# Per-token norm factors spread over the partitions by TensorE transposes instead of a VectorE diagonal and a ones-matmul

A Trainium2 kernel in raw Bass, reviewed for correctness before it was run.

## The reference

~~~python
import jax
import jax.numpy as jnp
from jax import lax
import numpy as np
D_MODEL = 1024
BATCH = 1
SEQ = 256
DEPTH = 2
DEC_BATCH = 8
DEC_SEQ = 16
PAST_LEN = 512
CHUNK = 64
N_MIXERS = 2
N_GLA = (DEPTH + 1) // 2
N_SGU = DEPTH // 2
GLA_HEADS = 4
GLA_KEY = D_MODEL // 2
GLA_VAL = D_MODEL
GLA_DK = GLA_KEY // GLA_HEADS
GLA_DV = GLA_VAL // GLA_HEADS
GLA_GATE_RANK = 16
GLA_TAU = 16.0
GLA_IN = 2 * GLA_KEY + 2 * GLA_VAL + GLA_GATE_RANK
SGU_CHUNK = 128
SGU_GROUPS = 4
SGU_HALF = 3 * D_MODEL
SGU_GROUP_DIM = SGU_HALF // SGU_GROUPS
D_FF = 4 * D_MODEL
NORM_EPS = 1e-6
LN_EPS = 1e-5
kernel_name = "gla_sgu_macaron_stream_step"
def rms_norm(x, g):
    xf = x.astype(jnp.float32)
    y = xf * lax.rsqrt(jnp.mean(xf * xf, axis=-1, keepdims=True) + NORM_EPS)
    return (y * g.astype(jnp.float32)).astype(x.dtype)
def layer_norm(x, g, b):
    xf = x.astype(jnp.float32)
    mu = jnp.mean(xf, axis=-1, keepdims=True)
    xc = xf - mu
    y = xc * lax.rsqrt(jnp.mean(xc * xc, axis=-1, keepdims=True) + LN_EPS)
    return (y * g.astype(jnp.float32) + b.astype(jnp.float32)).astype(x.dtype)
def swiglu_ffn(x, w_gate, w_up, w_down):
    return (jax.nn.silu(x @ w_gate) * (x @ w_up)) @ w_down
def gla_chunk(S, chunk):
    q, k, v, g = chunk
    b = jnp.cumsum(g, axis=1)
    b_last = b[:, -1]
    qf = q.astype(jnp.float32)
    kf = k.astype(jnp.float32)
    vf = v.astype(jnp.float32)
    qg = qf * jnp.exp(b)
    kg = kf * jnp.exp(-b)
    kd = kf * jnp.exp(b_last[:, None] - b)
    L = q.shape[1]
    mask = jnp.tril(jnp.ones((L, L), dtype=bool))
    A = jnp.where(mask, jnp.einsum('bthd,bshd->bhts', qg, kg), 0.0)
    o = jnp.einsum('bhts,bshv->bthv', A, vf) + jnp.einsum('bthd,bhdv->bthv', qg, S)
    S_new = jnp.exp(b_last)[..., None] * S + jnp.einsum('bshd,bshv->bhdv', kd, vf)
    return S_new, o
def gla_mixer(x, S0, w_in, w_gate2, b_gate, g_norm, w_out):
    B, T, _ = x.shape
    L = min(T, CHUNK)
    N = T // L
    h = x @ w_in
    q, k, v, r, zg = jnp.split(
        h, [GLA_KEY, 2 * GLA_KEY, 2 * GLA_KEY + GLA_VAL, 2 * GLA_KEY + 2 * GLA_VAL], axis=-1)
    g = jax.nn.log_sigmoid((zg @ w_gate2 + b_gate).astype(jnp.float32)) / GLA_TAU
    q = q * (GLA_DK ** -0.5)
    def heads(t, d):
        return jnp.moveaxis(t.reshape(B, N, L, GLA_HEADS, d), 1, 0)
    S, o = lax.scan(gla_chunk, S0.astype(jnp.float32),
                    (heads(q, GLA_DK), heads(k, GLA_DK), heads(v, GLA_DV), heads(g, GLA_DK)))
    o = jnp.moveaxis(o, 0, 1).reshape(B, T, GLA_HEADS, GLA_DV)
    o = rms_norm(o, g_norm).astype(x.dtype).reshape(B, T, GLA_VAL)
    y = (o * jax.nn.silu(r)) @ w_out
    return y, S
def sgu_mixer(x, w_in, b_in, ln_g, ln_b, w_s, b_s, w_out):
    B, T, _ = x.shape
    L = min(T, SGU_CHUNK)
    N = T // L
    z = jax.nn.gelu(x @ w_in + b_in, approximate=False)
    u, v = jnp.split(z, 2, axis=-1)
    v = layer_norm(v, ln_g, ln_b)
    w = jnp.tril(w_s[:, :L, :L])
    vg = v.reshape(B, N, L, SGU_GROUPS, SGU_GROUP_DIM)
    mixed = jnp.einsum('gts,bnsgc->bntgc', w, vg) + b_s[:, :L].T[:, :, None]
    y = (u * mixed.reshape(B, T, SGU_HALF)) @ w_out
    return y, v
def setup_inputs(seed: int = 0) -> dict:
    key = jax.random.key(seed)
    ks = jax.random.split(key, 24)
    D = D_MODEL
    def nrm(k, shape, scale):
        return jax.random.normal(k, shape, jnp.float32) * scale
    return {
        "x_prompt": nrm(ks[0], (BATCH, SEQ, D), 1.0),
        "x_sample": nrm(ks[1], (DEC_BATCH, DEC_SEQ, D), 1.0),
        "state_gla": nrm(ks[2], (N_GLA, DEC_BATCH, GLA_HEADS, GLA_DK, GLA_DV), 1.0),
        "norm_pre": 1.0 + nrm(ks[3], (DEPTH, 3, D), 0.05),
        "norm_post": 1.0 + nrm(ks[4], (DEPTH, 3, D), 0.05),
        "ffn_w_gate": nrm(ks[5], (DEPTH, 2, D, D_FF), D ** -0.5),
        "ffn_w_up": nrm(ks[6], (DEPTH, 2, D, D_FF), D ** -0.5),
        "ffn_w_down": nrm(ks[7], (DEPTH, 2, D_FF, D), D_FF ** -0.5),
        "gla_w_in": nrm(ks[8], (N_GLA, D, GLA_IN), D ** -0.5),
        "gla_w_gate2": nrm(ks[9], (N_GLA, GLA_GATE_RANK, GLA_KEY), GLA_GATE_RANK ** -0.5),
        "gla_b_gate": nrm(ks[10], (N_GLA, GLA_KEY), 0.1),
        "gla_norm": 1.0 + nrm(ks[11], (N_GLA, GLA_DV), 0.05),
        "gla_w_out": nrm(ks[12], (N_GLA, GLA_VAL, D), GLA_VAL ** -0.5),
        "sgu_w_in": nrm(ks[13], (N_SGU, D, 2 * SGU_HALF), D ** -0.5),
        "sgu_b_in": nrm(ks[14], (N_SGU, 2 * SGU_HALF), 0.02),
        "sgu_ln_g": 1.0 + nrm(ks[15], (N_SGU, SGU_HALF), 0.05),
        "sgu_ln_b": nrm(ks[16], (N_SGU, SGU_HALF), 0.02),
        "sgu_w_s": nrm(ks[17], (N_SGU, SGU_GROUPS, SGU_CHUNK, SGU_CHUNK), SGU_CHUNK ** -0.5),
        "sgu_b_s": 1.0 + nrm(ks[18], (N_SGU, SGU_GROUPS, SGU_CHUNK), 0.05),
        "sgu_w_out": nrm(ks[19], (N_SGU, SGU_HALF, D), SGU_HALF ** -0.5),
    }
def reference(x_prompt, x_sample, state_gla, norm_pre, norm_post, ffn_w_gate, ffn_w_up,
              ffn_w_down, gla_w_in, gla_w_gate2, gla_b_gate, gla_norm, gla_w_out,
              sgu_w_in, sgu_b_in, sgu_ln_g, sgu_ln_b, sgu_w_s, sgu_b_s, sgu_w_out):
    def block(x, s0, i):
        j = i // N_MIXERS
        h = swiglu_ffn(rms_norm(x, norm_pre[i, 0]), ffn_w_gate[i, 0], ffn_w_up[i, 0], ffn_w_down[i, 0])
        x = x + 0.5 * rms_norm(h, norm_post[i, 0])
        hn = rms_norm(x, norm_pre[i, 1])
        if i % N_MIXERS == 0:
            h, st = gla_mixer(hn, s0, gla_w_in[j], gla_w_gate2[j], gla_b_gate[j], gla_norm[j], gla_w_out[j])
        else:
            h, st = sgu_mixer(hn, sgu_w_in[j], sgu_b_in[j], sgu_ln_g[j], sgu_ln_b[j],
                              sgu_w_s[j], sgu_b_s[j], sgu_w_out[j])
        x = x + rms_norm(h, norm_post[i, 1])
        h = swiglu_ffn(rms_norm(x, norm_pre[i, 2]), ffn_w_gate[i, 1], ffn_w_up[i, 1], ffn_w_down[i, 1])
        x = x + 0.5 * rms_norm(h, norm_post[i, 2])
        return x, st
    xp, xs = x_prompt, x_sample
    gla_p, gla_s, sgu_s = [], [], []
    for i in range(DEPTH):
        j = i // N_MIXERS
        if i % N_MIXERS == 0:
            s0_p = jnp.zeros((xp.shape[0], GLA_HEADS, GLA_DK, GLA_DV), jnp.float32)
            xp, sp = block(xp, s0_p, i)
            xs, ss = block(xs, state_gla[j], i)
            gla_p.append(sp.astype(x_prompt.dtype))
            gla_s.append(ss.astype(x_sample.dtype))
        else:
            xp, _ = block(xp, None, i)
            xs, vs = block(xs, None, i)
            sgu_s.append(vs)
    gla_state_prompt = jnp.stack(gla_p)
    gla_state_sample = jnp.stack(gla_s)
    sgu_v_sample = jnp.stack(sgu_s)
    return (xp, xs, gla_state_prompt, gla_state_sample, sgu_v_sample)
_drawn_inputs = setup_inputs
def setup_inputs(seed=0):
    import zlib
    import numpy as np
    out = dict(_drawn_inputs(seed))
    spreads = {}
    factors = {'sgu_ln_b': 2.861, 'sgu_b_s': 2.933}
    for name, (base, spread) in spreads.items():
        noise = np.random.default_rng([zlib.crc32(name.encode()), seed]).standard_normal(out[name].shape)
        drawn = base * np.exp(spread * noise) if base else spread * noise
        out[name] = jnp.asarray(drawn.astype(out[name].dtype))
    for name, factor in factors.items():
        out[name] = (out[name] * factor).astype(out[name].dtype)
    return out
~~~

## The kernel before

This version passed the check below.

Parts that the change does not touch are left out, as marked.

~~~python
from contextlib import ExitStack
import concourse.bass as bass
from concourse import mybir
F32 = mybir.dt.float32
F32R = mybir.dt.float32r
U32 = mybir.dt.uint32
ALU = mybir.AluOpType
ACT = mybir.ActivationFunctionType
P = 128
WIDE = 256
KT = 8
BANK = 512
RMS_EPS = 1e-6
def build_trunk(nc, a, outs, plan):
    seq, D = a["x_prompt"].shape[1:]
    dec_batch, dec_seq = a["x_sample"].shape[:2]
    NP = seq // P
    NT = NP + 1
    TOK = NT * P
    DK = D // P
    FF = a["ffn_w_gate"].shape[-1]
    FK = FF // P
    assert dec_batch * dec_seq == P and DK == KT and TOK <= BANK
    FFN_CHUNKS = 2 * FF // WIDE + FF // (P * KT) * (D // WIDE)
    DOWN_STEPS = FK // KT
    QUARTERS = D // WIDE
    HEADS, DH, DV = a["state_gla"].shape[2:]
    VT = DV // P
    RANK = a["gla_w_gate2"].shape[1]
    GLA_TAU = 16.0
    GCH = 64
    assert DH == P and DV == WIDE and HEADS * DV == D and dec_seq <= GCH
    Q_CHUNKS = HEADS * DH // WIDE
    V_TILE = 4 * Q_CHUNKS
    R_TILE = V_TILE + HEADS * NT
    R_AT = 2 * Q_CHUNKS + HEADS
    OUT_AT = R_AT + HEADS
    DEC_BANKS = (3, 7, 2, 3)
    GLA_CHUNKS = OUT_AT + QUARTERS
    HALF = a["sgu_ln_g"].shape[1]
    SPATIAL = a["sgu_w_s"].shape[1]
    LN_EPS = 1e-5
    V_CHUNKS = HALF // WIDE
    SGU_STEPS = HALF // (P * KT)
    SGU_CHUNKS = 2 * V_CHUNKS + SGU_STEPS * QUARTERS
    U_TILE = NT * V_CHUNKS
    SGU_OUT_TILE = U_TILE + HALF // P
    PER_SET = KT * P // WIDE
# ... lines 49 to 58 left out
    CHUNKS = chunk0[-1]
# ... lines 60 to 63 left out
    with ExitStack() as ctx:
        def sb(name, shape, dt=F32):
            return ctx.enter_context(nc.sbuf_tensor(name + "_sb", shape, dt))
        def shared(*wanted):
            with ExitStack() as scope:
                return [scope.enter_context(nc.sbuf_tensor(name + "_sb", shape, dt))
                        for name, shape, dt in wanted]
        def sem(name):
            return ctx.enter_context(nc.semaphore(name))
# ... lines 73 to 81 left out
        x = sb("x", [P, DK, TOK])
        xhi = sb("xhi", [P, DK, TOK], F32R)
        xlo = sb("xlo", [P, DK, TOK], F32R)
        yg = sb("yg", [P, DK, TOK])
        raw = sb("raw", [P, 2, KT, WIDE])
        whi = sb("whi", [P, 2, KT, WIDE], F32R)
        wlo = sb("wlo", [P, 2, KT, WIDE], F32R)
        sq = sb("sq", [P, 2, TOK])
        acc = sb("acc", [P, TOK])
        diag = acc
        r_pre = sb("r_pre", [P, TOK])
        minus_half = sb("minus_half", [P, 1])
        mean_sq = sb("mean_sq", [P, NT])
        rstd = sb("rstd", [P, 2, NT])
        hhi, hlo, h_gate, h_up = shared(
            ("hhi", [P, FK, TOK], F32R), ("hlo", [P, FK, TOK], F32R),
            ("h_gate", [P, 2, TOK], F32), ("h_up", [P, 2, TOK], F32))
        (v_rows, qk, k_dec, s0, v_pair, log_g, e_neg, e_pos, olo, k_rows, scores, s_prompt, ot, z_rows, z_cols,
         wz, w_gate2, wz_hi, wz_lo) = shared(
# ... lines 101 to 131 left out
        NEXT = 2
        y_rows, = shared(("y_rows", [P, NT, D], F32))
        x_rows = yg[:, :, :].rearrange("p k t -> p (k t)").rearrange("p (n d) -> p n d", n=NT)
        banks = [ctx.enter_context(nc.psum_tensor(f"bank{i}", [P, BANK], F32)) for i in range(8)]
        proj = banks[:4]
        NPROJ = len(proj)
# ... lines 138 to 156 left out
        x_acc_pool = sem("x_acc_pool")
        y_sq = sem("y_sq")
        y_gain = sem("y_gain")
        y_acc = sem("y_acc")
        y_scaled = sem("y_scaled")
        y_scaled_pool = sem("y_scaled_pool")
        sums_ready = sem("sums_ready")
        mean_ready = sem("mean_ready")
        rstd_ready = sem("rstd_ready")
        diag_ready = sem("diag_ready")
        factor_ready = sem("factor_ready")
        pre_read = sem("pre_read")
        post_read = sem("post_read")
        silu_ready = sem("silu_ready")
        prod_ready = sem("prod_ready")
        h_hi = sem("h_hi")
        h_lo = sem("h_lo")
        gla_in = sem("gla_in")
        s0_in = [sem(f"s0_in{i}") for i in range(2)]
# ... lines 176 to 251 left out
        def _(sp):
            def by_k(w):
                return w.rearrange("(k p) c -> p k c", p=P)
            sp.dma_start(raw[:, 0], by_k(a["ffn_w_gate"][0, 0])[:, :, 0:WIDE]).then_inc(landed[0], 16)
            sp.dma_start(ident_tri[:, :, :], a["ident_tri"]).then_inc(const_in, 16)
            for i, half in enumerate((slice(0, D // 2), slice(D // 2, D))):
                sp.dma_start(x_rows[:, 0:NP, half], xp[:, :, half]).then_inc(x_in[i], 16)
# ... lines 259 to 314 left out
        def _(act):
# ... lines 316 to 373 left out
            for b, (kind, layer, which) in enumerate(plan):
# ... lines 375 to 400 left out
                if kind == "gla":
                    def tile_cols(buf, t):
                        return buf[:, :, t * P:(t + 1) * P]
                    act.wait_ge(gla_in, 48)
# ... lines 405 to 490 left out
        def _(dve):
# ... lines 492 to 495 left out
            def lo_x(b, k):
                dve.wait_ge(x_hi, DK * b + k + 1)
                dve.scalar_tensor_tensor(xlo[:, k, :], x[:, k, :], gain(g_pre, b, k), xhi[:, k, :].bitcast(F32),
                                         ALU.mult, ALU.subtract).then_inc(x_lo, 1)
            def split_next(n):
                dve.wait_ge(w_hi, n + 1)
                dve.tensor_tensor(next_lo[:, :, :], raw[:, 1], next_hi[:, :, :].bitcast(F32), ALU.subtract)\
                   .then_inc(w_lo, 1)
            def mean(s, features, scale=1.0):
                dve.wait_ge(sums_ready, s + 1)
                dve.tensor_scalar(mean_sq[:, :], stat[:, TOK:TOK + NT], 1 / (features * scale ** 2),
                                  RMS_EPS / scale ** 2, ALU.mult, ALU.add).then_inc(mean_ready, 1)
            def spread(s, buf):
                dve.wait_ge(rstd_ready, s + 1)
                dve.tensor_tensor(diag[:, :].rearrange("p (t f) -> p t f", t=NT),
                                  ident_tri[:, 0:1, :].to_broadcast([P, NT, P]),
                                  rstd[:, buf, :].to_broadcast([P, NT, P]), ALU.mult).then_inc(diag_ready, 1)
            def pre_acc(b):
                dve.wait_ge(x_sq, DK * (b + 1))
                dve.tensor_tensor(yg[:, 4:6, :], yg[:, 4:6, :], yg[:, 6:8, :], ALU.add).then_inc(x_acc, 1)
                dve.wait_ge(x_acc_pool, 2 * (b + 1))
                dve.wait_ge(x_acc, 3 * b + 1)
                dve.tensor_tensor(yg[:, 4:6, :], yg[:, 4:6, :], yg[:, 0:3:2, :], ALU.add).then_inc(x_acc, 1)
                dve.wait_ge(x_acc, 3 * b + 2)
                dve.tensor_tensor(yg[:, 4, :], yg[:, 4, :], yg[:, 5, :], ALU.add).then_inc(x_acc, 1)
            def output(b, n1, steps, started=False):
                if b > 0:
                    dve.wait_ge(y_scaled_pool, (DK - 2) * b)
                dve.memset(acc[:, :], 0.0).then_inc(y_acc, 1)
                for q in range(QUARTERS):
                    for step in range(steps):
# ... lines 527 to 532 left out
                    for j in range(2):
# ... lines 534 to 537 left out
                        dve.wait_ge(y_acc, DK * b + 1 + m)
                        dve.tensor_tensor(acc[:, :], acc[:, :], sq[:, j, :], ALU.add).then_inc(y_acc, 1)
            dve.memset(ones[:, :], 1.0).then_inc(consts_ready, 1)
            split_chunk(0, 0)
            dve.wait_ge(const_in, 32)
# ... lines 543 to 549 left out
            for b, (kind, layer, which) in enumerate(plan):
                n0, T0, last = chunk0[b], tile0[b], b == len(plan) - 1
                if kind == "ffn":
                    f0 = ff0[b]
                    def gate(it, first):
                        dve.wait_ge(w_used, n0 + 2 * it + 1)
                        for j in range(2):
                            if not first:
# ... lines 558 to 560 left out
                    def product(it, first):
                        T, f = T0 + 4 * it + 2, f0 + 2 * it
                        dve.wait_ge(w_used, n0 + 2 * it + 2)
                        for j in range(2):
                            if not first:
                                dve.wait_ge(h_lo, f + j - 1)
                            dve.tensor_tensor(h_up[:, j, :], proj[2 + j][:, 0:TOK], r_pre[:, :], ALU.mult)\
                               .then_inc(tile_out, 1)
                        for j in range(2):
                            dve.wait_ge(tile_out, T + j + 1)
                            dve.wait_ge(silu_ready, f + j + 1)
                            dve.tensor_tensor(h_up[:, j, :], h_up[:, j, :], h_gate[:, j, :], ALU.mult)\
                               .then_inc(prod_ready, 1)
                    pre_acc(b)
                    mean(stat0[b], D)
                    spread(stat0[b], 0)
                    split_chunk(n0 + 2, 0)
                    dve.wait_ge(pre_read, b + 1)
                    gate(0, b == 0)
                    product(0, b == 0)
                    split_chunk(n0 + 3, 1)
                    gate(1, False)
                    split_chunk(n0 + 4, 0)
                    with dve.Fori(2, FF // WIDE) as it:
                        product(it - 1, False)
# ... lines 586 to 589 left out
                    output(b, n0 + 2 * FF // WIDE, DOWN_STEPS)
                if kind == "gla":
                    dve.wait_ge(small_in, 64)
                    dve.memset(scores[:, :], 0.0).then_inc(scores_out, 1)
                    dve.wait_ge(wz_split, 1)
                    dve.tensor_tensor(wz_lo[:, :, :], wz[:, :, :], wz_hi[:, :, :].bitcast(F32), ALU.subtract)\
                       .then_inc(wz_split, 1)
                    pre_acc(b)
                    mean(stat0[b], D)
                    spread(stat0[b], 0)
                    dve.wait_ge(z_mm, 1)
                    for t in range(NT):
                        dve.tensor_scalar(z_rows[:, t, :], banks[7][:, t * RANK:(t + 1) * RANK], rstd[:, 0, t:t + 1],
                                          None, ALU.mult).then_inc(z_evac, 1)
                    split_chunk(n0 + 2, 0)
                    dve.wait_ge(pre_read, b + 1)
                    def evac_qk(i):
                        dve.wait_ge(w_used, n0 + i + 1)
                        which_qk, at = divmod(i, Q_CHUNKS)
                        for j in range(2):
# ... lines 610 to 612 left out
                    def evac_v(h):
                        dve.wait_ge(w_used, n0 + 2 * Q_CHUNKS + h + 1)
                        for t in range(NT):
                            dve.tensor_scalar(v_rows[:, t, h * DV:(h + 1) * DV], proj[(NT * h + t) % NPROJ][:, 0:DV],
                                              rstd[:, 0, t:t + 1], None, ALU.mult).then_inc(tile_out, 1)
                    evac_qk(0)
                    split_chunk(n0 + 3, 1)
# ... lines 620 to 655 left out
                    def gate_o(h):
                        dve.wait_ge(factor_ready, stat0[b] + 2 + h)
                        dve.wait_ge(o_out, VT * (h + 1))
                        dve.wait_ge(r_silu_done, VT * (h + 1))
# ... lines 660 to 662 left out
                        for i in range(VT):
                            dve.wait_ge(o_scaled, VT * h + i + 1)
                            dve.tensor_tensor(ot[:, i, :], ot[:, i, :], r_silu[:, VT * h + i, :], ALU.mult)\
                               .then_inc(o_gated, 1)
                        for i in range(VT):
                            dve.wait_ge(o_hi, VT * h + i + 1)
                            dve.tensor_tensor(olo[:, VT * h + i, :], ot[:, i, :], ohi[:, VT * h + i, :].bitcast(F32),
                                              ALU.subtract).then_inc(o_lo, 1)
                    for h in range(HEADS):
                        if h > 0:
                            spread(stat0[b] + h, 1)
                        dve.wait_ge(scores_mm, h + 1)
                        if h == 0:
                            dve.wait_ge(scores_out, 1)
                        for t in range(NT):
                            cols = slice(t * P, (t + 1) * P)
                            dve.copy_predicated(scores[:, cols], tri_tok[t].bitcast(U32), banks[2][:, cols])\
                               .then_inc(scores_out, 1)
                        dve.wait_ge(tile_out, T0 + R_TILE)
                        for i in range(2):
                            dve.tensor_scalar(v_pair[:, i, :], v_rows[:, NP, h * DV:(h + 1) * DV],
                                              pair_mask[:, i:i + 1], None, ALU.mult).then_inc(vp_done, 1)
                        for c in range(seq // GCH):
                            product = banks[7 if c % 2 == 0 else 2][:, c // 2 * DV:(c // 2 + 1) * DV]
# ... lines 687 to 691 left out
                            else:
                                dve.wait_ge(s_done, seq // GCH * h + c)
                                dve.scalar_tensor_tensor(s_prompt[:, c, :], s_prompt[:, c - 1, :],
                                                         e_pos[:, h, (c + 1) * GCH - 1:(c + 1) * GCH], product,
                                                         ALU.mult, ALU.add).then_inc(s_done, 1)
                        split_chunk(n0 + R_AT + h + 1, (h + 1) % 2)
                        if h > 0:
                            gate_o(h - 1)
                        dve.wait_ge(o_sq, VT * (h + 1))
                        dve.tensor_tensor(acc[:, :], sq[:, 0, :], sq[:, 1, :], ALU.add).then_inc(o_acc, 1)
                        for c in range(dec_batch):
                            dve.wait_ge(dec_mm, dec_batch // 2 * h + c // 2 + 1)
                            last_token = seq + (c + 1) * dec_seq - 1
                            state = s0[:, h % 2, c, :]
                            dve.scalar_tensor_tensor(state, state, e_pos[:, h, last_token:last_token + 1],
                                                     banks[DEC_BANKS[c // 2]][:, c % 2 * DV:(c % 2 + 1) * DV],
                                                     ALU.mult, ALU.add).then_inc(dec_done, 1)
                        mean(stat0[b] + 1 + h, DV)
                        dve.wait_ge(w_used, n0 + R_AT + h + 1)
                        for i in range(VT):
                            dve.tensor_tensor(r_silu[:, VT * h + i, :], proj[i][:, 0:TOK], r_pre[:, :], ALU.mult)\
                               .then_inc(tile_out, 1)
                    spread(stat0[b] + HEADS, 1)
                    split_chunk(n0 + OUT_AT + 1, 1)
                    gate_o(HEADS - 1)
                    output(b, n0 + OUT_AT, 1, started=True)
                if kind == "sgu":
                    def v_evac(i):
                        dve.wait_ge(rows_in[i % 2], 16 * (i // 2 + 1))
                        dve.wait_ge(w_used, n0 + i + 1)
                        for t in range(NT):
                            bank = banks[4 + t] if i == 1 and t > 0 else proj[(NT * i + t) % NPROJ]
                            dve.scalar_tensor_tensor(v_at(i, t), bank[:, 0:WIDE],
                                                     rstd[:, 0, t:t + 1], feat_rows[:, i % 2, 0, :],
                                                     ALU.mult, ALU.add).then_inc(tile_out, 1)
                    def v_stats(i):
                        for t in range(NT):
                            dve.wait_ge(v_act, NT * i + t + 1)
                            dve.bn_stats(ln_stats[:, t, i, :], v_at(i, t)).then_inc(v_stat, 1)
                    def normalise(i):
                        for t in range(NT):
                            dve.tensor_scalar(v_at(i, t), v_at(i, t), ln_mean_var[:, t, 0:1], ln_rstd[:, t:t + 1],
                                              ALU.subtract, ALU.mult).then_inc(ln_norm, 1)
                    def u_product(i):
                        for j in range(2):
                            dve.wait_ge(u_act, 2 * i + j + 1)
                            dve.wait_ge(mix_out, 4 * i + 2 * j + 2)
                            dve.tensor_tensor(u_tile[:, j, :], u_tile[:, j, :], mixed[:, j, :], ALU.mult)\
                               .then_inc(u_prod, 1)
                    pre_acc(b)
                    split_chunk(n0 + 2, 0)
                    mean(stat0[b], D)
                    spread(stat0[b], 0)
                    v_evac(0)
                    for i in range(1, V_CHUNKS):
                        if i > 1:
                            split_chunk(n0 + i + 1, (i + 1) % 2)
                        v_evac(i)
                        if i == 3:
                            dve.wait_ge(ws_mm, 1)
                            for w, mask in enumerate((ident_tri[:, 1:2, :], ident_tri[:, 3:4, :])):
                                dve.tensor_tensor(w_turned[:, w], banks[5 + w][:, :].rearrange("p (g t) -> p g t", g=SPATIAL),
                                                  mask.to_broadcast([P, SPATIAL, P]), ALU.mult).then_inc(ws_done, 1)
                        v_stats(i - 1)
                    v_stats(V_CHUNKS - 1)
# ... lines 757 to 765 left out
                    for i in range(V_CHUNKS):
# ... lines 767 to 774 left out
                        for j in range(2):
                            g = (2 * i + j) * SPATIAL // (HALF // P)
                            for at, size, span in ((0, seq, P), (seq, P, dec_seq)):
                                cut = lambda buf: buf.rearrange("p (c l) -> p c l", l=span)
                                dve.tensor_tensor(cut(mixed[:, j, at:at + size]), cut(banks[5 + j][:, at:at + size]),
                                                  b_spatial[:, g:g + 1, 0:span].to_broadcast([P, size // span, span]),
                                                  ALU.add).then_inc(mix_out, 1)
                        dve.wait_ge(w_used, n0 + V_CHUNKS + i + 1)
                        for j in range(2):
                            if i > 0:
# ... lines 785 to 791 left out
                if last:
                    dve.wait_ge(rstd_ready, s + 1)
                    dve.wait_ge(x_rows_out, 2 * NT)
                    for half in range(2):
                        dve.wait_ge(turned, 3 + half)
                        for t in range(NT):
                            rows = y_rows[:, t, half * BANK:(half + 1) * BANK]
                            dve.scalar_tensor_tensor(rows, (row_banks, proj)[half][t][:, :], rstd[:, 1, t:t + 1], rows,
                                                     ALU.mult, ALU.add).then_inc(y_ready, 1)
                    continue
                spread(s, 1)
                dve.wait_ge(factor_ready, s + 1)
                dve.tensor_tensor(yg[:, 0, :], yg[:, 0, :], stat[:, 0:TOK], ALU.mult).then_inc(y_scaled, 1)
                for k in range(DK):
                    if k < 2:
                        dve.wait_ge(y_scaled, 2 * b + k + 1)
                    else:
                        dve.wait_ge(y_scaled_pool, (DK - 2) * b + k - 1)
                    dve.tensor_tensor(x[:, k, :], x[:, k, :], yg[:, k, :], ALU.add).then_inc(x_new, 1)
                    if k == 0:
                        dve.wait_ge(post_read, b + 1)
                        dve.tensor_tensor(yg[:, 1, :], yg[:, 1, :], acc[:, :], ALU.mult).then_inc(y_scaled, 1)
                    if k != 1:
                        lo_x(b + 1, max(k - 1, 0))
                lo_x(b + 1, DK - 1)
        @block.gpsimd
        def _(pool):
            def power(s, buf):
                pool.wait_ge(mean_ready, s + 1)
                pool.tensor_tensor(rstd[:, buf, :], mean_sq[:, :], minus_half[:, :].to_broadcast([P, NT]), ALU.pow)\
                    .then_inc(rstd_ready, 1)
            def pre_acc(b):
                for k in (0, 2):
# ... lines 825 to 829 left out
            for b, (kind, layer, which) in enumerate(plan):
# ... lines 831 to 845 left out
                if kind == "sgu":
                    j = layer // 2
                    def load_bias(i):
                        pool.dma_start(feat_rows[:, i % 2, 0, :], a["sgu_b_in"][j:j + 1, HALF + i * WIDE:
                                       HALF + (i + 1) * WIDE].to_broadcast([P, WIDE])).then_inc(rows_in[i % 2], 16)
                    pool.wait_ge(x_new, DK * b + 1)
                    load_bias(0)
# ... lines 853 to 856 left out
                    pool.dma_start(b_spatial[:, :, :].rearrange("p g t -> p (g t)"), a["sgu_b_s"][j:j + 1].rearrange(
                        "a g t -> a (g t)").to_broadcast([P, SPATIAL * P])).then_inc(ws_in, 16)
                    pool.wait_ge(ws_zero, 1)
                    for c in range(dec_batch):
# ... lines 861 to 886 left out
                if kind == "sgu":
                    def load_ln(i):
                        for which_row, name in enumerate(("sgu_ln_g", "sgu_ln_b")):
                            pool.dma_start(feat_rows[:, i % 2, which_row, :], a[name][j:j + 1, i * WIDE:(i + 1) * WIDE]
                                           .to_broadcast([P, WIDE])).then_inc(rows_in[i % 2], 16)
                    def affine(i):
                        at = i % PER_SET * WIDE
# ... lines 894 to 938 left out
                for k in range(2, DK):
                    pool.tensor_tensor(yg[:, k, :], yg[:, k, :], acc[:, :], ALU.mult).then_inc(y_scaled_pool, 1)
        @block.tensor
        def _(pe):
# ... lines 943 to 949 left out
                for t in range(NT):
                    mm = pe.matmul(stat[:, TOK + t:TOK + t + 1], part[:, t * P:(t + 1) * P], ones[:, 0:1],
                                   start=t == 0, stop=last is None, skip_group_check=True)
                if last is not None:
                    pe.wait_ge(y_sq, ready)
                    for t in range(NT):
                        mm = pe.matmul(stat[:, TOK + t:TOK + t + 1], last[:, t * P:(t + 1) * P], ones[:, 0:1],
                                       start=False, stop=t == NT - 1, skip_group_check=True)
                mm.then_inc(sums_ready, 1)
            def factors(s):
                pe.wait_ge(diag_ready, s + 1)
                pe.matmul(stat[:, 0:TOK], ones[:, :], diag[:, :], start=True, stop=True).then_inc(factor_ready, 1)
            def multiply_rows(out, slot, k, t, start, stop):
                cols = slice(t * P, (t + 1) * P)
                w_hi_part, w_lo_part = weights[slot]
                pe.matmul(out, xhi[:, k, cols], w_hi_part[:, k, :], start=start, stop=False)
                pe.matmul(out, xhi[:, k, cols], w_lo_part[:, k, :], start=False, stop=False)
                return pe.matmul(out, xlo[:, k, cols], w_hi_part[:, k, :], start=False, stop=stop)
            def first_chunk(b):
                pe.wait_ge(w_lo, chunk0[b] + 1)
                if b > 0:
                    pe.wait_ge(tile_out, tile0[b])
                for k in range(KT):
                    pe.wait_ge(x_hi, DK * b + k + 1)
                    for lo_ready in (False, True):
                        if lo_ready:
                            pe.wait_ge(x_lo, DK * b + k + 1)
                        for j in range(NT if plan[b][0] == "sgu" else 2):
# ... lines 978 to 990 left out
                            for i, (stationary, moving) in enumerate(passes):
                                mm = pe.matmul(out, stationary, moving, start=k == 0 and not lo_ready and i == 0,
                                               stop=k == KT - 1 and lo_ready)
                mm.then_inc(w_used, 1)
            def pre_sums(b):
                pe.wait_ge(x_acc, 3 * (b + 1))
                if b > 0:
                    pe.wait_ge(post_read, b)
                sums(yg[:, 4, :])
            def tile(bank, slot, j, midway=None):
                for k in range(KT):
                    if midway and k == KT // 2:
# ... lines 1003 to 1009 left out
                                          src[:, half * DK // 2 + k, t * P:(t + 1) * P], ident)
                mm.then_inc(turned, 1)
            def output(b, n1, T1, steps, rhs, in_order=False):
                def group(q, parity):
                    if in_order and q == 0:
                        pe.wait_ge(tile_out, T1)
                        pe.wait_ge(w_lo, n1 + 1)
                        for k in range(KT):
                            if k == KT // 2:
                                factors(stat0[b] + HEADS)
                            pe.wait_ge(rhs(0)[2], k + 1)
                            for j in range(2):
                                mm = multiply(proj[j][:, 0:TOK], 0, k, j, rhs(0)[0][:, k, :], rhs(0)[1][:, k, :],
                                              k == 0, k == KT - 1)
                                if k == KT - 1:
                                    mm.then_inc((y_first, w_used)[j], 1)
                        return
                    pe.wait_ge(tile_out, T1 + 2 * q - 2)
                    for step in range(steps):
# ... lines 1029 to 1033 left out
                        for j in range(2):
# ... lines 1035 to 1039 left out
                            if j == 0 and step == steps - 1:
                                mm.then_inc(y_first, 1)
                        mm.then_inc(w_used, 1)
                        if (b, q) == (len(plan) - 1, QUARTERS - 1) and step < 3:
                            if step > 0:
                                pe.wait_ge(x_rows_out, NT * step)
                            turn((x, x, yg)[step], step % 2, row_banks)
                pairs_of_groups(pe, group, in_order or b == len(plan) - 1)
                pe.wait_ge(y_acc, DK * (b + 1))
                pe.wait_ge(pre_read, b + 1)
                if kind == "gla":
                    pe.wait_ge(o_scaled, HEADS * VT)
                sums(acc, sq[:, 1, :], DK * (b + 1))
                if b + 1 < len(plan):
                    factors(stat0[b + 1] - 1)
                else:
                    pe.wait_ge(tile_out, tile0[b + 1])
                    turn(yg, 1, proj)
            pe.wait_ge(const_in, 32)
            pe.wait_ge(consts_ready, 2)
            for k in range(DK):
                if k % (DK // 2) == 0:
                    pe.wait_ge(x_in[2 * k // DK], 32)
                if k >= len(free_banks):
# ... lines 1064 to 1066 left out
                                        ident)
                last.then_inc(xt_ready, 1)
            for b, (kind, layer, which) in enumerate(plan):
                n0, T0 = chunk0[b], tile0[b]
                first_chunk(b)
                if kind == "ffn":
                    pe.wait_ge(w_lo, n0 + 2)
                    tile(2, NEXT, 0)
                    pre_sums(b)
                    tile(3, NEXT, 1, lambda: factors(stat0[b])).then_inc(w_used, 1)
                    with pe.Fori(1, FF // WIDE) as it:
                        for slot in range(2):
                            pe.wait_ge(w_lo, n0 + 2 * it + slot + 1)
                            pe.wait_ge(tile_out, T0 + 4 * it + 2 * slot - 2)
                            tile(2 * slot, slot, 0)
                            tile(2 * slot + 1, slot, 1).then_inc(w_used, 1)
                    output(b, n0 + 2 * FF // WIDE, T0 + 2 * FK, DOWN_STEPS,
                           lambda step: (hhi[:, KT * step:KT * (step + 1), :], hlo[:, KT * step:KT * (step + 1), :],
                                         h_lo, ff0[b] + KT * (step + 1)))
                if kind == "gla":
# ... lines 1087 to 1097 left out
                    def v_chunk(h, after_first=None):
                        i = 2 * Q_CHUNKS + h
                        pe.wait_ge(w_lo, n0 + i + 1)
                        for t in range(NT):
                            T = T0 + V_TILE + NT * h + t
                            pe.wait_ge(tile_out, T - NPROJ + 1)
                            out = proj[(NT * h + t) % NPROJ][:, 0:DV]
                            for k in range(KT):
                                mm = multiply_rows(out, i % 2, k, t, k == 0, k == KT - 1)
                            if t == 0 and after_first:
                                after_first()
                        mm.then_inc(w_used, 1)
                    pe.wait_ge(w_lo, n0 + 2)
                    tile(2, NEXT, 0)
                    pre_sums(b)
                    tile(3, NEXT, 1, lambda: factors(stat0[b])).then_inc(w_used, 1)
                    pe.wait_ge(z_evac, NT)
                    for t in range(NT):
                        mm = pe.matmul(banks[6][0:RANK, t * P:(t + 1) * P], z_rows[:, t, :], ident,
                                       start=True, stop=True)
                    mm.then_inc(z_mm, 1)
                    pe.wait_ge(w_lo, n0 + 3)
                    pe.wait_ge(tile_out, T0 + 2)
                    x_tile(2, 0)
                    pe.wait_ge(z_turned, 2)
# ... lines 1123 to 1126 left out
                    mm.then_inc(z_mm, 1)
                    x_tile(2, 1).then_inc(w_used, 1)
                    pe.wait_ge(w_lo, n0 + 4)
                    pe.wait_ge(tile_out, T0 + 4)
                    x_tile(3, 0)
                    x_tile(3, 1).then_inc(w_used, 1)
                    v_chunk(0)
                    def cumulate():
# ... lines 1135 to 1143 left out
                    for h in range(HEADS):
# ... lines 1145 to 1155 left out
                            pe.wait_ge(k_decayed, h + 1)
                            for t in range(NT):
                                cols = slice(t * P, (t + 1) * P)
                                mm = pe.transpose(banks[3][:, cols], k_dec[:, h, cols], ident)
                            mm.then_inc(k_turned, 1)
                        pe.wait_ge(w_lo, n0 + R_AT + h + 1)
                        pe.wait_ge(tile_out, T0 + R_TILE + VT * h - (1 if h > 0 else NT))
                        x_tile(R_AT + h, 0, scores_and_keys)
                        if h > 0:
                            factors(s - 1)
                        pe.wait_ge(k_out, h + 1)
                        pe.wait_ge(scores_out, 1 + NT * (h + 1))
                        for c in (0, 2, 1, 3):
                            rows, t = slice(c % 2 * GCH, (c % 2 + 1) * GCH), c // 2
                            mm = pe.matmul(banks[7 if c % 2 == 0 else 2][:, t * DV:(t + 1) * DV],
                                           k_rows[rows, t * P:(t + 1) * P], v_h[rows, t, :], start=True, stop=True)
                            if t == 1:
                                mm.then_inc(kv_mm, 1)
                        if h > 0:
# ... lines 1175 to 1187 left out
                        def states():
# ... lines 1189 to 1208 left out
                            sums(acc)
                        x_tile(R_AT + h, 1, states).then_inc(w_used, 1)
                    output(b, n0 + OUT_AT, T0 + R_TILE + HEADS * VT, 1, lambda step: (ohi, olo, o_lo, 0), True)
                if kind == "sgu":
# ... lines 1213 to 1220 left out
                        return mm
                    for i in range(1, 4):
                        pe.wait_ge(w_lo, n0 + i + 1)
                        for t in range(NT):
                            mm = v_tile(i, i, t)
                            if i == 1 and t == 0:
                                pre_sums(b)
                        mm.then_inc(w_used, 1)
                        if i == 1:
                            factors(stat0[b])
                        if i == 3:
                            pe.wait_ge(tile_out, T0 + 2 * NT)
                            pe.wait_ge(ws_in, 16 * (dec_batch + 2))
                            for which_w in range(2):
                                for g in range(SPATIAL):
                                    mm = pe.transpose(banks[5 + which_w][:, g * P:(g + 1) * P],
                                                      w_rows[:, which_w, g, :], ident)
                            mm.then_inc(ws_mm, 1)
                    with pe.Fori(1, V_CHUNKS // 4) as it:
                        for c in range(4):
                            pe.wait_ge(w_lo, n0 + 4 * it + c + 1)
                            for t in range(NT):
                                mm = v_tile(4 * it + c, c, t)
                            mm.then_inc(w_used, 1)
                    pe.wait_ge(ws_done, 2)
                    for i in range(V_CHUNKS):
# ... lines 1247 to 1249 left out
                        if i == 0:
                            tile(1, 0, 1).then_inc(w_used, 1)
                        pe.wait_ge(ln_done, i + 1)
                        if i > 0:
# ... lines 1254 to 1262 left out
                        if i > 0:
                            tile(2 * (i % 2) + 1, i % 2, 1).then_inc(w_used, 1)
                    output(b, n0 + 2 * V_CHUNKS, T0 + SGU_OUT_TILE, SGU_STEPS,
                           lambda step: (uhi[step], ulo[step], u_lo, KT * (step + 1)))
# ... lines 1267 to 1279 left out
PLAN = [("ffn", 0, 0), ("gla", 0, 1), ("ffn", 0, 2), ("ffn", 1, 0), ("sgu", 1, 1), ("ffn", 1, 2)]
def kernel(**inputs):
# ... lines 1282 to 1287 left out
    a = {name: nc.dram_tensor(name, value.shape, mybir.dt.from_np(value.dtype), kind="ExternalInput").ap()
# ... lines 1289 to 1295 left out
    outs = {name: nc.dram_tensor(name, shape, F32, kind="ExternalOutput").ap() for name, shape in shapes.items()}
# ... lines 1297 to 1300 left out
~~~

## The change

The RMS factors in `rstd` hold one value per token on the partitions, and `stat[:, 0:TOK]` must hold them along the free dimension on every partition. The old path had VectorE build `diag` from the identity and `rstd`, then TensorE multiply it by `ones`. The new `factors(s, buf)` transposes a broadcast column of `rstd` directly, one 128-token tile at a time. This removes a VectorE instruction per statistic, the `diag` alias of `acc` and the `diag_ready` semaphore, and shortens the chain from the sums to the factors.

~~~diff
--- before.py
+++ after.py
@@ -87,9 +87,8 @@
         whi = sb("whi", [P, 2, KT, WIDE], F32R)
         wlo = sb("wlo", [P, 2, KT, WIDE], F32R)
         sq = sb("sq", [P, 2, TOK])
         acc = sb("acc", [P, TOK])
-        diag = acc
         r_pre = sb("r_pre", [P, TOK])
         minus_half = sb("minus_half", [P, 1])
         mean_sq = sb("mean_sq", [P, NT])
         rstd = sb("rstd", [P, 2, NT])
@@ -162,9 +161,8 @@
         y_scaled_pool = sem("y_scaled_pool")
         sums_ready = sem("sums_ready")
         mean_ready = sem("mean_ready")
         rstd_ready = sem("rstd_ready")
-        diag_ready = sem("diag_ready")
         factor_ready = sem("factor_ready")
         pre_read = sem("pre_read")
         post_read = sem("post_read")
         silu_ready = sem("silu_ready")
@@ -504,13 +502,8 @@
             def mean(s, features, scale=1.0):
                 dve.wait_ge(sums_ready, s + 1)
                 dve.tensor_scalar(mean_sq[:, :], stat[:, TOK:TOK + NT], 1 / (features * scale ** 2),
                                   RMS_EPS / scale ** 2, ALU.mult, ALU.add).then_inc(mean_ready, 1)
-            def spread(s, buf):
-                dve.wait_ge(rstd_ready, s + 1)
-                dve.tensor_tensor(diag[:, :].rearrange("p (t f) -> p t f", t=NT),
-                                  ident_tri[:, 0:1, :].to_broadcast([P, NT, P]),
-                                  rstd[:, buf, :].to_broadcast([P, NT, P]), ALU.mult).then_inc(diag_ready, 1)
             def pre_acc(b):
                 dve.wait_ge(x_sq, DK * (b + 1))
                 dve.tensor_tensor(yg[:, 4:6, :], yg[:, 4:6, :], yg[:, 6:8, :], ALU.add).then_inc(x_acc, 1)
                 dve.wait_ge(x_acc_pool, 2 * (b + 1))
@@ -572,9 +565,8 @@
                             dve.tensor_tensor(h_up[:, j, :], h_up[:, j, :], h_gate[:, j, :], ALU.mult)\
                                .then_inc(prod_ready, 1)
                     pre_acc(b)
                     mean(stat0[b], D)
-                    spread(stat0[b], 0)
                     split_chunk(n0 + 2, 0)
                     dve.wait_ge(pre_read, b + 1)
                     gate(0, b == 0)
                     product(0, b == 0)
@@ -595,9 +587,8 @@
                     dve.tensor_tensor(wz_lo[:, :, :], wz[:, :, :], wz_hi[:, :, :].bitcast(F32), ALU.subtract)\
                        .then_inc(wz_split, 1)
                     pre_acc(b)
                     mean(stat0[b], D)
-                    spread(stat0[b], 0)
                     dve.wait_ge(z_mm, 1)
                     for t in range(NT):
                         dve.tensor_scalar(z_rows[:, t, :], banks[7][:, t * RANK:(t + 1) * RANK], rstd[:, 0, t:t + 1],
                                           None, ALU.mult).then_inc(z_evac, 1)
@@ -668,10 +659,8 @@
                             dve.wait_ge(o_hi, VT * h + i + 1)
                             dve.tensor_tensor(olo[:, VT * h + i, :], ot[:, i, :], ohi[:, VT * h + i, :].bitcast(F32),
                                               ALU.subtract).then_inc(o_lo, 1)
                     for h in range(HEADS):
-                        if h > 0:
-                            spread(stat0[b] + h, 1)
                         dve.wait_ge(scores_mm, h + 1)
                         if h == 0:
                             dve.wait_ge(scores_out, 1)
                         for t in range(NT):
@@ -710,9 +699,8 @@
                         dve.wait_ge(w_used, n0 + R_AT + h + 1)
                         for i in range(VT):
                             dve.tensor_tensor(r_silu[:, VT * h + i, :], proj[i][:, 0:TOK], r_pre[:, :], ALU.mult)\
                                .then_inc(tile_out, 1)
-                    spread(stat0[b] + HEADS, 1)
                     split_chunk(n0 + OUT_AT + 1, 1)
                     gate_o(HEADS - 1)
                     output(b, n0 + OUT_AT, 1, started=True)
                 if kind == "sgu":
@@ -740,9 +728,8 @@
                                .then_inc(u_prod, 1)
                     pre_acc(b)
                     split_chunk(n0 + 2, 0)
                     mean(stat0[b], D)
-                    spread(stat0[b], 0)
                     v_evac(0)
                     for i in range(1, V_CHUNKS):
                         if i > 1:
                             split_chunk(n0 + i + 1, (i + 1) % 2)
@@ -798,9 +785,8 @@
                             rows = y_rows[:, t, half * BANK:(half + 1) * BANK]
                             dve.scalar_tensor_tensor(rows, (row_banks, proj)[half][t][:, :], rstd[:, 1, t:t + 1], rows,
                                                      ALU.mult, ALU.add).then_inc(y_ready, 1)
                     continue
-                spread(s, 1)
                 dve.wait_ge(factor_ready, s + 1)
                 dve.tensor_tensor(yg[:, 0, :], yg[:, 0, :], stat[:, 0:TOK], ALU.mult).then_inc(y_scaled, 1)
                 for k in range(DK):
                     if k < 2:
@@ -955,11 +941,13 @@
                     for t in range(NT):
                         mm = pe.matmul(stat[:, TOK + t:TOK + t + 1], last[:, t * P:(t + 1) * P], ones[:, 0:1],
                                        start=False, stop=t == NT - 1, skip_group_check=True)
                 mm.then_inc(sums_ready, 1)
-            def factors(s):
-                pe.wait_ge(diag_ready, s + 1)
-                pe.matmul(stat[:, 0:TOK], ones[:, :], diag[:, :], start=True, stop=True).then_inc(factor_ready, 1)
+            def factors(s, buf):
+                pe.wait_ge(rstd_ready, s + 1)
+                for t in range(NT):
+                    mm = pe.transpose(stat[:, t * P:(t + 1) * P], rstd[:, buf, t:t + 1].to_broadcast([P, P]), ident)
+                mm.then_inc(factor_ready, 1)
             def multiply_rows(out, slot, k, t, start, stop):
                 cols = slice(t * P, (t + 1) * P)
                 w_hi_part, w_lo_part = weights[slot]
                 pe.matmul(out, xhi[:, k, cols], w_hi_part[:, k, :], start=start, stop=False)
@@ -1015,9 +1003,9 @@
                         pe.wait_ge(tile_out, T1)
                         pe.wait_ge(w_lo, n1 + 1)
                         for k in range(KT):
                             if k == KT // 2:
-                                factors(stat0[b] + HEADS)
+                                factors(stat0[b] + HEADS, 1)
                             pe.wait_ge(rhs(0)[2], k + 1)
                             for j in range(2):
                                 mm = multiply(proj[j][:, 0:TOK], 0, k, j, rhs(0)[0][:, k, :], rhs(0)[1][:, k, :],
                                               k == 0, k == KT - 1)
@@ -1050,9 +1038,9 @@
                 if kind == "gla":
                     pe.wait_ge(o_scaled, HEADS * VT)
                 sums(acc, sq[:, 1, :], DK * (b + 1))
                 if b + 1 < len(plan):
-                    factors(stat0[b + 1] - 1)
+                    factors(stat0[b + 1] - 1, 1)
                 else:
                     pe.wait_ge(tile_out, tile0[b + 1])
                     turn(yg, 1, proj)
             pe.wait_ge(const_in, 32)
@@ -1072,9 +1060,9 @@
                 if kind == "ffn":
                     pe.wait_ge(w_lo, n0 + 2)
                     tile(2, NEXT, 0)
                     pre_sums(b)
-                    tile(3, NEXT, 1, lambda: factors(stat0[b])).then_inc(w_used, 1)
+                    tile(3, NEXT, 1, lambda: factors(stat0[b], 0)).then_inc(w_used, 1)
                     with pe.Fori(1, FF // WIDE) as it:
                         for slot in range(2):
                             pe.wait_ge(w_lo, n0 + 2 * it + slot + 1)
                             pe.wait_ge(tile_out, T0 + 4 * it + 2 * slot - 2)
@@ -1109,9 +1097,9 @@
                         mm.then_inc(w_used, 1)
                     pe.wait_ge(w_lo, n0 + 2)
                     tile(2, NEXT, 0)
                     pre_sums(b)
-                    tile(3, NEXT, 1, lambda: factors(stat0[b])).then_inc(w_used, 1)
+                    tile(3, NEXT, 1, lambda: factors(stat0[b], 0)).then_inc(w_used, 1)
                     pe.wait_ge(z_evac, NT)
                     for t in range(NT):
                         mm = pe.matmul(banks[6][0:RANK, t * P:(t + 1) * P], z_rows[:, t, :], ident,
                                        start=True, stop=True)
@@ -1161,9 +1149,9 @@
                         pe.wait_ge(w_lo, n0 + R_AT + h + 1)
                         pe.wait_ge(tile_out, T0 + R_TILE + VT * h - (1 if h > 0 else NT))
                         x_tile(R_AT + h, 0, scores_and_keys)
                         if h > 0:
-                            factors(s - 1)
+                            factors(s - 1, 1)
                         pe.wait_ge(k_out, h + 1)
                         pe.wait_ge(scores_out, 1 + NT * (h + 1))
                         for c in (0, 2, 1, 3):
                             rows, t = slice(c % 2 * GCH, (c % 2 + 1) * GCH), c // 2
@@ -1226,9 +1214,9 @@
                             if i == 1 and t == 0:
                                 pre_sums(b)
                         mm.then_inc(w_used, 1)
                         if i == 1:
-                            factors(stat0[b])
+                            factors(stat0[b], 0)
                         if i == 3:
                             pe.wait_ge(tile_out, T0 + 2 * NT)
                             pe.wait_ge(ws_in, 16 * (dec_batch + 2))
                             for which_w in range(2):
~~~

## The check

The check is the build for the chip, then a run in the instruction-level simulator with its race detector on. The run must end, and the outputs must be finite and agree with the reference within bounds. The ways it can end:

A. it passes
B. a data race: two accesses to the same memory (SBUF, PSUM or DRAM) that nothing orders, a PSUM bank conflict among them
C. a semaphore race: a wait that different increments can meet, or an increment or clear that is not ordered with a wait and can change what the wait sees
D. deadlock or hang: instructions wait on each other for ever, whether the build finds the cycle, the simulator stops, or the run times out
E. NaN or inf turns up in an output or on the way
F. wrong values: finite, but they differ from the reference by more than the check allows
G. a read of memory that was never written or still holds another tile's data, or an access out of bounds
H. the build refuses the kernel: no space, an operand or instruction that the hardware rules do not allow, or a check of the builder such as low-precision accumulation
I. the chip stops the program with an error

## The review, before the run

**Arithmetic of the new `factors`.** `transpose(out, in, ident)` gives `in.T @ ident`. With `in[p, i] = rstd[p]`, `out[i, j] = rstd[j]` on every row, which is what `ones.T @ diag` gave. Shapes are [128,128] fp32 on both sides. `rstd[:, buf, t:t+1].to_broadcast([P, P])` has the form already used for `minus_half`. The `buf` arguments match: 0 for each pre-norm, 1 for head norms and post-norms.

**PSUM bank `stat`.** Each transpose may clear the bank's bits, as the old `start=True` matmul did. Every `sums` group is finished by then. VectorE's read in `mean` precedes `mean_ready`, then Pool's `rstd_ready`, then PE's write. Only the last of the three transposes increments `factor_ready`, so the count stays one per statistic.

**`stat` reused across heads.** `gate_o(h-1)` comes before `mean(stat0[b] + 1 + h, DV)` on VectorE, so the next `factors` is ordered behind it.

**`rstd` now read by PE.** Pool rewrites buffer 1 for head h+1 only after `mean_ready`. That follows PE's later `sums`, which follows `factors(s - 1, 1)`. This is safe.

**`mean_sq` rewritten by VectorE.** The next `mean` waits for `sums_ready`. PE issues those sums after a `factors` that waited for the previous `rstd_ready`. This is safe.

**`acc` no longer overwritten by the diagonal.** The output `memset` still waits for `y_scaled_pool`. The head loop's write to `acc` follows `gate_o(h-1)`, which waits for `factor_ready`, hence for PE's earlier `sums(acc)`. This is safe.

**Deadlock.** PE now waits for `rstd_ready` at the points where it waited for `diag_ready`, which was later in the same chain. No new cycle appears.

**Other users of the deleted wait.** `spread` also held `dve.wait_ge(rstd_ready, s + 1)`. That was VectorE's ordering behind Pool's `power`, so every direct VectorE read of `rstd` has to be checked.

- FFN: VectorE reads `r_pre` after `dve.wait_ge(pre_read, b + 1)`, which follows `factor_ready`. Safe.
- Last block: it keeps its own `dve.wait_ge(rstd_ready, s + 1)`. Safe.
- GLA `evac_v`: it runs after the `pre_read` wait. Safe.
- GLA `z_rows`: VectorE now runs `mean(stat0[b], D)`, `dve.wait_ge(z_mm, 1)`, then `tensor_scalar(..., rstd[:, 0, t:t + 1], ...)`. The `pre_read` wait comes only later.
- SGU `v_evac(0)` and `v_evac(1)`: they wait for `rows_in` and `w_used` at n0+1 and n0+2. PE reaches both counts before `factors(stat0[b], 0)`.

The GLA case decides. `z_mm` reaches 1 at the projection into `banks[7]`. That matmul must lie in the omitted PE lines before `v_chunk`, since everything from there to `pe.wait_ge(z_evac, NT)` is shown and does not contain it. In PE order it is ahead of `pre_sums(b)`, so `z_mm >= 1` says nothing about this block's sums, still less about Pool's `pow`.

VectorE's `mean` increments `mean_ready`. From there Pool's write of `rstd[:, 0, :]` and VectorE's read of the same bytes run on two engines with no wait between them. With `stat0[1] = 2`, VectorE would need `rstd_ready >= 3`; the last value this path guarantees is from block 0.

VectorE is likely to arrive first, because `z_mm` can already be met. It would then read block 0's factors, which are finite but belong to another norm. The race detector should report the pair before the outputs are compared. Block 0 is an FFN and has no such read, so the first exposure is the GLA block.

The place that deserves the least trust is the `z_rows` evacuation after `dve.wait_ge(z_mm, 1)`, then `v_evac(0)`.

A 5%, B 84%, C 2%, D 1%, E 1%, F 4%, G 1%, H 2%, I 0%.

Forecast: B

## The result

The version failed with a data race.

~~~text
RaceCondition: Single-core race (core 0)
WRITE(rstd_sb) without proper synchronization with prior op READ(rstd_sb) which is DVE instruction #201, but this WRITE is only synchronized with DVE instructions through #200.
Prior Instruction I-2060 : DVE TensorScalarPtr wait:S[z_mm]>=1 out=[dt.float32@z_rows_sb_set:[[48, 128], [1, 16]]] in=[dt.float32@bank7_set:[[512, 128], [1, 16]], dt.float32@rstd_sb_set:[[6, 128], [1, 1]]] op0=AluOpType.mult reverse0=False op1=AluOpType.bypass reverse1=False apply_transpose=False is_tensor_scalar_addr=False is_scalar_tensor_tensor=False is_tensor_tensor_scan=False negate_second_output=False  update:S[z_evac]++1
Current Instruction I-3593 :  PL TensorTensor wait:S[mean_ready]>=3 out=[dt.float32@rstd_sb_set:[[6, 128], [1, 3]]] in=[dt.float32@mean_sq_sb_set:[[3, 128], [1, 3]], dt.float32@minus_half_sb_set:[[1, 128], [0, 3]]] op=AluOpType.pow  update:S[rstd_ready]++1
~~~

## The repair

A later version passed the same check. Against the failing version:

~~~diff
--- before.py
+++ after.py
@@ -582,18 +582,19 @@
                     output(b, n0 + 2 * FF // WIDE, DOWN_STEPS)
                 if kind == "gla":
                     dve.wait_ge(small_in, 64)
                     dve.memset(scores[:, :], 0.0).then_inc(scores_out, 1)
                     dve.wait_ge(wz_split, 1)
                     dve.tensor_tensor(wz_lo[:, :, :], wz[:, :, :], wz_hi[:, :, :].bitcast(F32), ALU.subtract)\
                        .then_inc(wz_split, 1)
                     pre_acc(b)
                     mean(stat0[b], D)
+                    dve.wait_ge(rstd_ready, stat0[b] + 1)
                     dve.wait_ge(z_mm, 1)
                     for t in range(NT):
                         dve.tensor_scalar(z_rows[:, t, :], banks[7][:, t * RANK:(t + 1) * RANK], rstd[:, 0, t:t + 1],
                                           None, ALU.mult).then_inc(z_evac, 1)
                     split_chunk(n0 + 2, 0)
                     dve.wait_ge(pre_read, b + 1)
                     def evac_qk(i):
                         dve.wait_ge(w_used, n0 + i + 1)
                         which_qk, at = divmod(i, Q_CHUNKS)
@@ -723,18 +724,19 @@
                     def u_product(i):
                         for j in range(2):
                             dve.wait_ge(u_act, 2 * i + j + 1)
                             dve.wait_ge(mix_out, 4 * i + 2 * j + 2)
                             dve.tensor_tensor(u_tile[:, j, :], u_tile[:, j, :], mixed[:, j, :], ALU.mult)\
                                .then_inc(u_prod, 1)
                     pre_acc(b)
                     split_chunk(n0 + 2, 0)
                     mean(stat0[b], D)
+                    dve.wait_ge(rstd_ready, stat0[b] + 1)
                     v_evac(0)
                     for i in range(1, V_CHUNKS):
                         if i > 1:
                             split_chunk(n0 + i + 1, (i + 1) % 2)
                         v_evac(i)
                         if i == 3:
                             dve.wait_ge(ws_mm, 1)
                             for w, mask in enumerate((ident_tri[:, 1:2, :], ident_tri[:, 3:4, :])):
                                 dve.tensor_tensor(w_turned[:, w], banks[5 + w][:, :].rearrange("p (g t) -> p g t", g=SPATIAL),
~~~

## Which parts matter

Each of these was run through the same check:

- only the part of the repair at lines 591 to 591 (from `dve.wait_ge(z_mm, 1)`) of the failing version: failed with a data race, as before
- only the part of the repair at lines 732 to 732 (from `v_evac(0)`) of the failing version: failed with a data race, as before

## Why

**The fault.** The deleted `spread` did two things. It built the diagonal, and it held `dve.wait_ge(rstd_ready, s + 1)`. That wait was also VectorE's only ordering behind Pool's `power` for the `z_rows` reads in the GLA block and for the `rstd` reads in `v_evac(0)` and `v_evac(1)`. The new `factors` moves the wait to TensorE with `pe.wait_ge(rstd_ready, s + 1)`, which orders TensorE, and orders VectorE only where VectorE waits for something that follows it.

**The GLA block, in VectorE order.**

- `mean(stat0[b], D)` writes `mean_sq` and increments `mean_ready`.
- `dve.wait_ge(z_mm, 1)` follows. `z_mm` is raised by TensorE.
- `tensor_scalar(z_rows[:, t, :], ..., rstd[:, 0, t:t + 1], ...)` then reads `rstd`.

The `z_mm` wait cannot stand in for the lost one. TensorE waits for `rstd_ready` inside `factors(stat0[b], 0)`. The first `z_mm` increment must come before `pe.wait_ge(z_evac, NT)`, and no increment stands in the shown lines between `v_chunk` and that wait. It therefore belongs to the earlier projection, ahead of `factors`.

On Pool, `power` itself waits for `mean_ready` and then writes `rstd[:, buf, :]`.

**The message.** Block 0 uses statistics 0 and 1, so the GLA pre-norm is statistic 2 and Pool waits for `mean_ready` >= 3, as printed. That wait covers VectorE up to its `mean`. The next VectorE instruction in the code is the first `z_rows` read, and its printed wait is `S[z_mm]>=1`. This fits "DVE instruction #201, but this WRITE is only synchronized with DVE instructions through #200". The tool names the read as the prior operation, so in that run VectorE got there before the new factors were written. Buffer 0 then still held block 0's factors.

**The SGU block.** The same gap stands before `v_evac(0)`. Its waits are `rows_in` and `w_used` >= n0+1. TensorE raises that count in `first_chunk`, before `pre_sums(b)`, so it is already met when `mean` runs. `v_evac(1)` waits for n0+2, which TensorE also raises before `factors(stat0[b], 0)`. From `v_evac(2)` on, the count lies behind `factors`, which has waited for `rstd_ready`.

**The repair.** It adds `dve.wait_ge(rstd_ready, stat0[b] + 1)` after `mean` in both blocks, at the value that `spread` used. Counted from the plan, these are 3 in GLA and 13 in SGU, taking two statistics per FFN and six for GLA. Each wait puts Pool's write of that block's pre-norm factors before VectorE's later reads of them. This cures the fault, because the reads must now see the new factors.

Both lines are needed: either one alone still fails with a data race. The other deleted `spread` calls (FFN, head loop, before the GLA output, post-norm) needed no replacement wait, since the version that passed has none there. The transposes, the `buf` argument and the removal of `diag` as an alias of `acc` are unchanged in that version, so they are not themselves the fault.

**Not settled.** The messages of the two partial runs are not printed, so it is inferred that the run with the GLA wait alone failed on an SGU read. The failing run's printed result is the race alone; no comparison of its outputs is shown.

## On a chip

Yes, by reasoning from the code; no chip run is shown. The Trainium skill's page "Trainium Architecture — The Big Picture" says the engines run in parallel and synchronise only through semaphores, so VectorE could scale `z_rows`, or the first SGU value chunks, with the factors of an earlier norm and give finite wrong results with no error.

## The review in hindsight

The forecast was right. The deciding step was to treat the deleted function as a wait as well as a computation: "`spread` also held `dve.wait_ge(rstd_ready, s + 1)`", followed by a check of direct VectorE reads of `rstd`, block by block. It then tested the waits that remained, placing the first `z_mm` increment ahead of `pre_sums(b)` and `w_used` n0+1 and n0+2 ahead of `factors`.

The count `rstd_ready >= 3`, the GLA block as first exposure and VectorE arriving first all agree with the tool's message. Naming `v_evac(0)` as a second place agrees with the partial runs, where the GLA wait alone did not pass. No real flaw shows.

## What to carry to other kernels

When a change deletes an instruction or moves it to another engine, list the waits that go with it and find what else on the old engine relied on them. For each later access there that the wait had ordered, name the remaining wait and find whether its increment can come before the producer's write has completed: a semaphore that can be met before then does not order the access behind the write. Look for the same pattern in every block, since here two sites each needed their own wait and repairing either one alone still failed.
